# A change to a kernel

A Trainium2 kernel in Tile. Each change is traced through the code before it is run; then its result is given, and at the end why.

## The inputs

From the reference program:

~~~python
D_MODEL = 2048
BATCH = 1
SEQ = 256
DEPTH = 2
N_MIXERS = 2
N_A = (DEPTH + 1) // 2
N_B = DEPTH // 2
S5_WIDTH = D_MODEL
S5_GROUP = 16
S5_GROUPS = S5_WIDTH // S5_GROUP
S5_STATE = 64
S5_DT_MIN = 1e-3
S5_DT_MAX = 1e-1
LRU_WIDTH = ((4 * D_MODEL // 3 + 255) // 256) * 256
LRU_BLOCKS = 16
LRU_BLOCK = LRU_WIDTH // LRU_BLOCKS
LRU_C = 8.0
CONV_WIDTH = 4
FFN_HIDDEN = ((8 * D_MODEL // 3 + 255) // 256) * 256
N_MOD = 6
EPS = 1e-6
kernel_name = "adaln_hybrid_s5_rglru_swiglu"
~~~

The reference program's inputs, by name, type and shape:

~~~text
x: float32 [1, 256, 2048]
c: float32 [1, 2048]
norm_g: float32 [2, 2, 2048]
w_ada: float32 [2, 2048, 12288]
b_ada: float32 [2, 12288]
s5_w_in: float32 [1, 2048, 2048]
s5_lam_re: float32 [1, 128, 64]
s5_lam_im: float32 [1, 128, 64]
s5_log_dt: float32 [1, 128]
s5_b_re: float32 [1, 128, 64, 16]
s5_b_im: float32 [1, 128, 64, 16]
s5_c_re: float32 [1, 128, 16, 64]
s5_c_im: float32 [1, 128, 16, 64]
s5_d: float32 [1, 2048]
s5_w_glu: float32 [1, 2048, 4096]
lru_w_in: float32 [1, 2048, 5632]
lru_conv_w: float32 [1, 4, 1, 2816]
lru_conv_b: float32 [1, 2816]
lru_w_rg: float32 [1, 16, 176, 176]
lru_b_rg: float32 [1, 2816]
lru_w_ig: float32 [1, 16, 176, 176]
lru_b_ig: float32 [1, 2816]
lru_lam: float32 [1, 2816]
lru_w_out: float32 [1, 2816, 2048]
ffn_w_gu: float32 [2, 2048, 11264]
ffn_w_down: float32 [2, 5632, 2048]
final_g: float32 [2048]
~~~

## The kernel

This version passes the check below. Parts that the changes do not touch are left out, as marked.

~~~python
import math
from contextlib import ExitStack
import numpy as np
import concourse.bass as bass
import concourse.tile as tile
from concourse import mybir
from concourse._compat import with_exitstack
from concourse.masks import make_identity
F32 = mybir.dt.float32
F32R = mybir.dt.float32r
I32 = mybir.dt.int32
AF = mybir.ActivationFunctionType
ALU = mybir.AluOpType
ADD, SUB, MUL = ALU.add, ALU.subtract, ALU.mult
PSUM = bass.MemoryType.PSUM
P = 128
T = 256
MAGIC = 12582912.0
LOG2E = 1.4426950408889634
LN2_HI = 0.693359375
LN2_LO = -2.12194440e-4
TWO_PI_A = 6.28125
TWO_PI_B = 0.0019350051879882812
TWO_PI_C = 2.0 * math.pi - TWO_PI_A - TWO_PI_B
PI_LIM = 3.1415925
def bc(ap, axis, n):
    ap = ap.unsqueeze(axis)
    shape = list(ap.shape)
    shape[axis] = n
    return ap.to_broadcast(shape)
def exp_ops(nc, tmp, out, z):
# ... lines 32 to 35 left out
    v.tensor_scalar(kf, zc, LOG2E, MAGIC, MUL, ADD)
    v.tensor_scalar(kf, kf, MAGIC, None, SUB)
    v.scalar_tensor_tensor(r, kf, -LN2_HI, zc, MUL, ADD)
    v.scalar_tensor_tensor(r, kf, -LN2_LO, r, MUL, ADD)
    yield
    cs = [1.0 / math.factorial(i) for i in range(8)]
    v.tensor_scalar(p, r, cs[7], None, MUL)
    for i in range(6, 0, -1):
        v.scalar_tensor_tensor(p, p, cs[i], r, ADD, MUL)
    v.tensor_scalar(p, p, 1.0, None, ADD)
    yield
    v.tensor_scalar(h, kf, 0.5, MAGIC, MUL, ADD)
    v.tensor_scalar(h, h, MAGIC, None, SUB)
    v.tensor_tensor(kf, kf, h, SUB)
    v.tensor_scalar(e1, h, 127.0, 8388608.0, ADD, MUL)
    v.tensor_scalar(e2, kf, 127.0, 8388608.0, ADD, MUL)
# ... lines 52 to 54 left out
class S5:
    def __init__(self, nc, const, gen, ps, lam, bcd, ident):
        self.nc, self.const, self.gen, self.ps = nc, const, gen, ps
        self.lam, self.bcd, self.ident = lam, bcd, ident
        self.work = None
        self.gt = {}
        self.bct = {}
    def load(self):
        self.lam_t = self.const.tile([P, 4, 64], F32, name="s5lam")
        self.nc.sync.dma_start(self.lam_t, self.lam)
    def load_bc(self, t):
        if t < 16:
            bct = self.gen.tile([P, 4, 4, 16], F32, tag="bct", bufs=2, name=f"bct{t}")
            self.nc.sync.dma_start(bct, self.bcd[t])
            self.bct[t] = bct
    def prep(self, w):
        nc, c = self.nc, self.const
        v, s = nc.vector, nc.scalar
        N = 64
        lr, li, ldt = (self.lam_t[:, i] for i in range(3))
        self.dsk = self.lam_t[:, 3]
        self.ag = c.tile([P, 2, N, 4], F32, name="s5ag")
        self.al = c.tile([P, 3, N, 5], F32, name="s5al")
        self.dec = c.tile([P, N], F32, name="s5dec")
        self.ph = c.tile([P, 2, 2, N, 8], F32, name="s5ph")
        self.gs = c.tile([P, 2, 4, 4, 32], F32, name="s5gs")
        self.ls = [c.tile([P, 2, 4, 5, 32], F32, name=f"s5ls{i}") for i in range(4)]
        self.d0 = [c.tile([P, 4, 64], F32, name=f"s5d0{i}") for i in range(2)]
        self.T = [c.tile([P, 4, 4, 32], F32, name=f"s5T{i}") for i in range(3)]
        self.id4 = c.tile([P, 32], F32, name="s5id")
# ... lines 85 to 87 left out
        for i in range(2):
            nc.gpsimd.memset(self.d0[i], 0.0)
        for i in range(3):
            nc.gpsimd.memset(self.T[i], 0.0)
        for q in range(4):
            v.tensor_copy(self.id4[32 * q:32 * q + 32], self.ident[32 * q:32 * q + 32, 32 * q:32 * q + 32])
        def one(nm):
            return w.tile([P, N], F32, tag=nm, name=nm)
        def two(nm):
            return w.tile([P, 2, N], F32, tag=nm, name=nm)
        mm = w.tile([P, 2, N, 4], F32, name="prm")
        nn = w.tile([P, 2, N, 4], F32, name="prn")
        ext = [mm.rearrange("p i n k -> p (i n k)")[:, N * i:N * i + N] for i in range(7)]
        def cmul(o, a, b):
            k = a.shape[3] if len(a.shape) == 4 else 0
            m, n = (mm[:, :, :, 0:k], nn[:, :, :, 0:k]) if k else (mm[:, :, :, 0], nn[:, :, :, 0])
            def wide(x):
                if not k:
                    return bc(x, 1, 2)
                return bc(x, 2, k)
            if k:
                for i in range(2):
                    v.tensor_tensor(m[:, i], a[:, i], wide(b[:, 0]), MUL)
                    v.tensor_tensor(n[:, i], a[:, i], wide(b[:, 1]), MUL)
            else:
                v.tensor_tensor(m, a, wide(b[:, 0]), MUL)
                v.tensor_tensor(n, a, wide(b[:, 1]), MUL)
            v.tensor_tensor(o[:, 0], m[:, 0], n[:, 1], SUB)
            v.tensor_tensor(o[:, 1], m[:, 1], n[:, 0], ADD)
        def normalise(a):
            m = mm[:, :, :, 0]
            v.tensor_tensor(m, a, a, MUL)
            v.tensor_tensor(m[:, 0], m[:, 0], m[:, 1], ADD)
            v.tensor_scalar(m[:, 0], m[:, 0], -0.5, 1.5, MUL, ADD)
            v.tensor_tensor(a, a, bc(m[:, 0], 1, 2), MUL)
        dt, z, th, mag = one("dt"), one("z"), one("th"), one("mag")
        yield from exp_ops(nc, ext, dt, ldt)
# ... lines 125 to 127 left out
        v.tensor_scalar(k, th, 1.0 / (2 * math.pi), MAGIC, MUL, ADD)
        v.tensor_scalar(k, k, MAGIC, None, SUB)
        v.scalar_tensor_tensor(r, k, -TWO_PI_A, th, MUL, ADD)
        v.scalar_tensor_tensor(r, k, -TWO_PI_B, r, MUL, ADD)
# ... lines 132 to 142 left out
        a1 = two("a1")
        v.tensor_tensor(a1, e, bc(mag, 1, 2), MUL)
        v.memset(self.ag[:, 0, :, 3], 1.0)
        v.memset(self.ag[:, 1, :, 3], 0.0)
# ... lines 147 to 153 left out
        nr, den, u1, u2 = r, k, z, th
        v.tensor_scalar(nr, a1[:, 0], -1.0, None, ADD)
        v.tensor_tensor(den, lr, lr, MUL)
        v.tensor_tensor(u1, li, li, MUL)
# ... lines 158 to 165 left out
        v.tensor_tensor(u2, nr, li, MUL)
        v.tensor_tensor(u1, u1, u2, SUB)
        v.tensor_tensor(f[:, 1], u1, den, MUL)
        yield
        for tau, pw in ((1, a1), (2, a2), (3, a3), (4, a4)):
            cmul(self.al[:, 0:2, :, tau], f, pw)
        v.tensor_scalar(self.al[:, 2], self.al[:, 1], -1.0, None, MUL)
        q1 = dt
        v.tensor_tensor(q1, mag, mag, MUL)
# ... lines 175 to 201 left out
    def gen_gl(self, t):
        if t >= 16:
            return
        nc, g = self.nc, self.gen
        e = nc.gpsimd
        bct = self.bct.pop(t)
        sl = slice(4 * t, 4 * t + 4)
        B = [bct[:, i] for i in range(2)]
        C = [bct[:, 2 + i] for i in range(2)]
        m = [g.tile([P, 4, 5, 16], F32, tag=f"gm{i}", bufs=1, name=f"gm{i}_{t}") for i in range(2)]
        def prod(out, a, pw, n):
            e.tensor_tensor(out[:, :, 0:n], bc(a, 2, n), bc(pw, 3, 16), MUL)
        agr, agi = self.ag[:, 0, sl], self.ag[:, 1, sl]
        alr, ali, aln = (self.al[:, i, sl] for i in range(3))
        for ri in range(2):
            for h in range(2):
                pp = slice(64 * h, 64 * h + 64)
                nc.scalar.activation(self.gs[pp, ri, :, 3, 16 * h:16 * h + 16], B[ri][pp], AF.Copy)
        for (x, pr, pi, dst, n, op1, pi2, op2) in (
                (C, alr, ali, self.ls[t % 4], 5, SUB, aln, SUB),
                (B, agr[:, :, 0:3], agi[:, :, 0:3], self.gs, 3, SUB, agi[:, :, 0:3], ADD)):
            for ri, (u, w_, op) in enumerate(((pr, pi, op1), (pi2, pr, op2))):
                prod(m[0], x[0], u, n)
                prod(m[1], x[1], w_, n)
                for h in range(2):
                    pp = slice(64 * h, 64 * h + 64)
                    e.tensor_tensor(dst[pp, ri, :, 0:n, 16 * h:16 * h + 16], m[0][pp, :, 0:n], m[1][pp, :, 0:n], op)
    def gen_p(self, t):
        if t >= 16:
            return
        nc, g = self.nc, self.gen
        sl = slice(4 * t, 4 * t + 4)
        pt = g.tile([P, 2, 4, 8, 8], F32, tag="pt", bufs=3, name=f"pt{t}")
        lo = [bc(self.ph[:, i, 0, sl], 2, 8) for i in range(2)]
        hi = [bc(self.ph[:, i, 1, sl], 3, 8) for i in range(2)]
        e = nc.vector if self.work else nc.gpsimd
        for i in range(2):
            if self.work:
                pm = self.work.tile([P, 2, 4, 8, 8], F32, tag="sm", bufs=1, name=f"pm{i}_{t}")
            else:
                pm = g.tile([P, 2, 4, 128], F32, tag="G", bufs=2, name=f"pm{i}_{t}")
                pm = pm[:, :, :, 0:64].rearrange("p i r (a b) -> p i r a b", a=8)
            e.tensor_tensor(pm[:, 0], lo[0], hi[i], MUL)
            e.tensor_tensor(pm[:, 1], lo[1], hi[1 - i], MUL)
            e.tensor_tensor(pt[:, i], pm[:, 0], pm[:, 1], ADD if i else SUB)
        d0 = self.d0[t % 2]
        nc.scalar.activation(d0[:, :, 1:64], bc(self.dec[:, sl], 2, 63), AF.Copy)
        self.gt.setdefault(t, {}).update(pt=pt, d0=d0)
    def gen2(self, t):
        if t >= 16:
            return []
        nc, g = self.nc, self.gen
        gs, ls = self.gs, self.ls[t % 4]
        d = self.gt.setdefault(t, {})
        d["T"] = T4 = self.T[t % 3]
        def tr(i):
            if i == 0:
                d["G"] = g.tile([P, 2, 4, 128], F32, tag="G", bufs=2, name=f"G{t}")
            pg = self.ps.tile([P, 4, 128], F32, tag="pg", bufs=1, name=f"pg{t}_{i}")
            for r in range(4):
                nc.tensor.transpose(pg[:, r], gs[:, i, r], self.ident)
            nc.scalar.activation(d["G"][:, i], pg, AF.Copy)
        def tt():
            d["tp"] = pt = self.ps.tile([P, 4, 32], F32, tag="pt", bufs=1, name=f"pt{t}")
            for i in range(2):
                for r in range(4):
                    nc.tensor.matmul(pt[32 * r:32 * r + 32], gs[:, i, r, 3], ls[:, i, r, 0:4], start=(i == 0),
                                     stop=(i == 1), tile_position=(0, 32 * r), skip_group_check=True)
            nc.vector.scalar_tensor_tensor(pt[:, 0], self.id4, self.dsk[:, 4 * t:4 * t + 1], pt[:, 0], MUL, ADD)
        def ev(q):
            for r in range(4):
                nc.scalar.activation(T4[32 * q:32 * q + 32, r, q:4], d["tp"][32 * r:32 * r + 32, 0:4 - q], AF.Copy)
        return [lambda: tr(0), tt, lambda: tr(1)] + [lambda q=q: ev(q) for q in range(4)]
    def u2(self, t, u):
        nc = self.nc
        U = self.work.tile([P, 4, 64], F32, tag="U2", bufs=2, name=f"U2_{t}")
        for r in range(4):
            for q in range(4):
                nc.scalar.activation(U[32 * q:32 * q + 32, r], u[32 * r:32 * r + 32, 64 * q:64 * q + 64], AF.Copy)
        self.gt[t]["U"] = U
    def states(self, t):
        if not 0 <= t < 16:
            return []
        nc, w = self.nc, self.work
        v = nc.vector
        d = self.gt[t]
        G, U = d["G"], d["U"]
        st = {}
        def mm(i, rr):
            if i == 0 and rr == 0:
                st["pv"] = self.ps.tile([P, 2, 4, 64], F32, tag="pv", bufs=1, name=f"pv{t}")
            for r in (rr, rr + 1):
                nc.tensor.matmul(st["pv"][:, i, r], G[:, i, r], U[:, r], start=True, stop=True)
        def chain():
            pt = d["pt"].rearrange("p i r a b -> p i (r a b)")
            d0 = d["d0"].rearrange("p r n -> p (r n)")
            vv = st["pv"].rearrange("p i r n -> p i (r n)")
            def wt(nm):
                return w.tile([P, 2, T], F32, tag=nm, bufs=1, name=f"{nm}_{t}")
            m, n, k = wt("sm"), wt("sn"), wt("sk")
            v.tensor_tensor(m, vv, bc(pt[:, 0], 1, 2), MUL)
            v.tensor_tensor(n, vv, bc(pt[:, 1], 1, 2), MUL)
            v.tensor_tensor(m[:, 0], m[:, 0], n[:, 1], ADD)
            v.tensor_tensor(m[:, 1], m[:, 1], n[:, 0], SUB)
            for i in range(2):
                v.tensor_tensor_scan(k[:, i], d0, m[:, i], 0.0, MUL, ADD)
            S = w.tile([P, 2, 4, 64], F32, tag="S", bufs=1, name=f"S_{t}")
            s_ = S.rearrange("p i r n -> p i (r n)")
            v.tensor_tensor(m, k, bc(pt[:, 0], 1, 2), MUL)
            v.tensor_tensor(n, k, bc(pt[:, 1], 1, 2), MUL)
            v.tensor_tensor(s_[:, 0], m[:, 0], n[:, 1], SUB)
            v.tensor_tensor(s_[:, 1], m[:, 1], n[:, 0], ADD)
            d["S"] = S
        return [lambda i=i, r=r: mm(i, r) for i in range(2) for r in (0, 2)] + [chain]
    def outs(self, t, done):
        if t < 0:
            return []
        nc = self.nc
        d = self.gt[t]
        ls = self.ls[t % 4]
        st = {}
        def out(r):
            U, S, T4 = d["U"], d["S"], d["T"]
            if r == 0:
                st["py"] = self.ps.tile([P, 4, 64], F32, tag="py", bufs=1, name=f"py{t}")
            py = st["py"]
            nc.tensor.matmul(py[:, r], T4[:, r], U[:, r], start=True, stop=False, skip_group_check=True)
            for j in range(2):
                nc.tensor.matmul(py[:, r, 1:64], ls[:, j, r, 1:5], S[:, j, r, 0:63],
                                 start=False, stop=(j == 1), skip_group_check=True)
        def fin(q):
            for r in range(4):
                done(t, r, q, st["py"][32 * q:32 * q + 32, r])
            if q == 3:
                del self.gt[t]
        return [lambda r=r: out(r) for r in range(4)] + [lambda q=q: fin(q) for q in range(4)]
class Stream:
    def __init__(self, nc, raw, spl, items, nraw, npiece, cond, condz, ones, raw_mod):
        self.nc, self.raw, self.spl = nc, raw, spl
        self.items, self.nraw, self.npiece = items, nraw, npiece
        self.cond, self.condz, self.ones, self.mod = cond, condz, ones, raw_mod
        self.loaded = 0
        self.done = 0
        self.tiles = {}
        self.pieces = []
        self.live = 0
        self.part = 0
        self.ps = None
        self.ew = None
        self.bank = None
        self.rows = None
    def load(self, upto):
        while self.loaded < min(upto, len(self.items)):
            kind, ap, n = self.items[self.loaded]
            t = self.raw.tile([P, 2048], F32, tag="raw", name=f"raw{self.loaded}")
            nk = n if kind == "w" else 16
            self.nc.sync.dma_start(t[:, 0:nk * P], ap)
            self.tiles[self.loaded] = t
            self.loaded += 1
    def step(self):
        nc = self.nc
        i = self.done
        self.load(i + self.nraw)
        kind, _, n = self.items[i]
        t = self.tiles[i]
        if kind != "w":
            getattr(self, "ada_" + kind)(t, n)
            self.done += 1
            return
        h = (n + 1) // 2
        a, b = ((0, h), (h, n))[self.part]
        k = b - a
        wh = self.spl.tile([P, 8, P], F32R, tag="wh", name=f"wh{i}_{a}")
        wl = self.spl.tile([P, 8, P], F32R, tag="wl", name=f"wl{i}_{a}")
        src = t[:, a * P:b * P]
        dh = wh[:, 0:k].rearrange("p k m -> p (k m)")
        nc.scalar.activation(dh, src, AF.Copy)
        nc.vector.tensor_tensor(wl[:, 0:k].rearrange("p k m -> p (k m)"), src, dh.bitcast(F32), SUB)
        for j in range(k):
            self.pieces.append((wh[:, j], wl[:, j], j == k - 1))
        self.live += 1
        self.part += 1
        if self.part == 2:
            self.part = 0
            self.done += 1
    def ada_a(self, t, n):
        self.nc.vector.tensor_tensor_reduce(t, t, self.cond, 1.0, 0.0, MUL, ADD, self.mod[:, n:n + 1])
    def ada_p(self, t, n):
        nc = self.nc
        q = n % 4
        if q == 0:
            self.bank = self.ps.tile([P, 512], F32, tag="pa", bufs=1, name=f"pa{n}")
        for c in range(4):
            nc.tensor.matmul(self.bank[32 * c:32 * c + 32], self.condz[:, 4 * q + c], t[:, 512 * c:512 * c + 512],
                             start=(q == 0), stop=(q == 3), tile_position=(0, 32 * c), skip_group_check=True)
        if q == 1:
            self.rows_out()
        if q == 3:
            rows = self.ew.tile([P, 512], F32, tag="par", bufs=1, name=f"par{n}")
            nc.scalar.activation(rows, self.bank, AF.Copy)
            self.rows = (rows, n)
    ada_q = ada_p
    def rows_out(self):
        if self.rows:
            nc, (rows, n) = self.nc, self.rows
            pc = self.ps.tile([P, 4], F32, tag="pc", bufs=1, name=f"pc{n}")
            for j in range(4):
                nc.tensor.matmul(pc[:, j:j + 1], rows[:, j * P:j * P + P], self.ones[:, 0:1], start=True, stop=True)
            nc.vector.tensor_copy(self.mod[:, n - 3:n + 1], pc)
            self.rows = None
    def fill(self, n):
        while n and self.done < len(self.items) and self.items[self.done][0] == "q":
            self.step()
            n -= 1
    def upto(self, n):
        while self.done < n:
            self.step()
    def ahead(self, n=1000):
        while n and self.done < len(self.items):
            kind = self.items[self.done][0]
            if kind == "q" or kind == "w" and self.live >= self.npiece:
                return
            self.step()
            n -= 1
    def next(self):
        if not self.pieces:
            self.ahead()
        self.cur = self.pieces.pop(0)
        return self.cur[0], self.cur[1]
    def used(self):
        if self.cur[2]:
            self.live -= 1
            self.ahead()
    def take(self, n):
        while len(self.pieces) < n:
            self.step()
        out, self.pieces = self.pieces[:n], self.pieces[n:]
        return out
    def free(self, n):
        self.live -= n
        self.ahead()
class Model:
    def __init__(self, ctx, tc, d, out):
        self.ctx, self.tc, self.nc, self.d, self.out = ctx, tc, tc.nc, d, out
        self.side = []
    def pump(self, n=1):
        while self.side and n:
            try:
                next(self.side[0])
                n -= 1
            except StopIteration:
                self.side.pop(0)
    def mac(self, bank, w, x, first, last):
        mm = self.nc.tensor.matmul
        wh, wl = w
        if first:
            mm(bank, wh, x, start=True, stop=False, skip_group_check=True)
            mm(bank[:, 0], wl, x[:, 0], start=False, stop=False, skip_group_check=True)
        else:
            mm(bank[:, 0], wl, x[:, 0], start=False, stop=False, skip_group_check=True)
            mm(bank, wh, x, start=False, stop=last, skip_group_check=True)
    def product(self, ps, rhs, nk, name):
        bank = self.bank(ps, name)
        for k in range(nk):
            self.mac(bank, self.st.next(), rhs(k), k == 0, k == nk - 1)
            self.st.used()
        return bank
    def product2(self, banks, rhs, nk=16, n=16, after={}):
        for k in range(nk):
            if k % n == 0:
                w = self.st.take(2 * n)
            for i in range(2):
                self.mac(banks[i], w[n * i + k % n][0:2], rhs(k), k == 0, k == nk - 1)
            if w[k % n][2]:
                self.st.free(2)
            for f in after.get(k, ()):
                f()
    def bank(self, ps, name):
        return ps.tile([P, 2, T], F32, tag="mm", name=name)
    def halves(self, pool, bank, dst, name):
        nc = self.nc
        lo = pool.tile([P, T], F32, tag="evlo", bufs=2, name=f"lo_{name}")
        nc.scalar.activation(lo, bank[:, 1], AF.Copy)
        nc.vector.tensor_tensor(dst, bank[:, 0], lo, ADD)
    def split(self, dst, src):
        self.nc.scalar.activation(dst[:, 0], src, AF.Copy)
        self.nc.vector.tensor_tensor(dst[:, 1], src, dst[:, 0].bitcast(F32), SUB)
    def mods(self, layer, which):
        b = layer * 96 + which * 16
        m = self.mod[:, b:b + 16]
        self.nc.vector.tensor_tensor(m, self.modr[:, b:b + 16], self.bada[:, b:b + 16], ADD)
        return m
    def scale(self, layer, which):
        sc = self.mods(layer, 3 * which + 1)
        self.sh = self.mods(layer, 3 * which)
        self.gsc = self.gscs[:, layer, which]
        self.nc.vector.scalar_tensor_tensor(self.gsc, sc, 1.0, self.ng[:, 2 * layer + which], ADD, MUL)
    def sq_add(self, k):
        nc = self.nc
        if k == 0:
            nc.scalar.activation(self.acc, self.X[:, k], AF.Square)
            return
        sq = self.sqp.tile([P, T], F32, tag="sq", bufs=2, name=f"sq{k}")
        nc.scalar.activation(sq, self.X[:, k], AF.Square)
        if k < 15:
            nc.vector.tensor_tensor(self.acc, self.acc, sq, ADD)
        self.sq = sq
    def norm_stat(self, ps, name):
        nc = self.nc
        var = self.ew.tile([P, 2], F32, tag="var", bufs=1, name=f"var_{name}")
        rs = self.ew.tile([P, 2], F32, tag="rs", bufs=1, name=f"rs_{name}")
        banks = [ps.tile([P, 2, T], F32, tag="nrm", bufs=2, name=f"nrm{h}_{name}") for h in range(2)]
        for h in range(2):
            nc.tensor.matmul(banks[h][:, 0, 0:1], self.acc[:, h * P:h * P + P], self.ones[:, 0:1],
                             start=True, stop=False)
        yield
        for h in range(2):
            nc.tensor.matmul(banks[h][:, 0, 0:1], self.sq[:, h * P:h * P + P], self.ones[:, 0:1],
                             start=False, stop=True)
            nc.vector.tensor_scalar(var[:, h:h + 1], banks[h][:, 0, 0:1], 1.0 / 2048.0, 1e-6, MUL, ADD)
        nc.gpsimd.tensor_tensor(rs, var, self.mhalf, ALU.pow)
        yield
        dg = self.ew.tile([P, 2, P], F32, tag="dgn", bufs=1, name=f"dgn_{name}")
        bank = ps.tile([P, 2, T], F32, tag="nrm", bufs=2, name=f"nrb_{name}")
        for h in range(2):
            nc.vector.tensor_scalar(dg[:, h], self.ident, rs[:, h:h + 1], None, MUL)
            nc.tensor.matmul(bank[:, 0, h * P:h * P + P], self.ones, dg[:, h], start=True, stop=True)
        self.rs = bank[:, 0]
    def norm_apply(self, rs, name):
        nc, st = self.nc, self.st
        ts = {}
        def scaled(k):
            ts[k] = self.ew.tile([P, T], F32, tag="nt1", bufs=4, name=f"nt{name}_{k}")
            nc.scalar.activation(ts[k], self.X[:, k], AF.Copy, scale=self.gsc[:, k:k + 1])
        rsb = self.ew.tile([P, T], F32, tag="rsb", bufs=1, name=f"rsb_{name}")
        for k in (1, 3, 5):
            scaled(k)
        nc.scalar.activation(rsb, rs, AF.Copy)
        def norm(k):
            if k >= 16:
                return
            if k % 2:
                nc.gpsimd.tensor_tensor(ts[k], ts[k], rsb, MUL)
            else:
                ts[k] = self.ew.tile([P, T], F32, tag="nt0", bufs=2, name=f"nt{name}_{k}")
                nc.vector.scalar_tensor_tensor(ts[k], self.X[:, k], self.gsc[:, k:k + 1], rs, MUL, MUL)
            nc.scalar.activation(self.H[:, k, 0], ts[k], AF.Identity, bias=self.sh[:, k:k + 1])
        def low(k):
            nc.vector.scalar_tensor_tensor(self.H[:, k, 1], ts[k], self.sh[:, k:k + 1],
                                           self.H[:, k, 0].bitcast(F32), ADD, SUB)
        norm(0)
        norm(1)
        norm(2)
        scaled(7)
        for k in range(0, 16, 2):
            low(k)
            norm(k + 3)
            norm(k + 4)
            low(k + 1)
            if k + 9 < 16:
                scaled(k + 9)
            if k == 2:
                st.rows_out()
    def modulate(self, ps, name):
        st = self.st
        st.ps, st.ew = ps, self.ew
        stat = self.norm_stat(ps, name)
        next(stat)
        st.fill(2)
        next(stat)
        st.fill(2)
        st.ahead(1)
        next(stat, None)
        st.ahead(1)
        self.norm_apply(self.rs, name)
    def rhs_h(self, k):
        return self.H[:, k]
    def ffn(self, layer, perm, nxt):
        nc, tc = self.nc, self.tc
        with ExitStack() as c:
            hp = c.enter_context(tc.tile_pool(name=f"ffn{layer}", bufs=1))
            ps = c.enter_context(tc.tile_pool(name=f"ffnps{layer}", bufs=4, space=PSUM))
            self.ew = hp
            self.modulate(ps, f"f{layer}")
            hid = hp.tile([P, 22, 2, T], F32R, name=f"hid{layer}")
            for half in range(2):
                for j in range(22):
                    nm = f"{layer}_{half}_{j}"
                    if j == 0 and half == 0:
                        bg, bu = self.bank(ps, f"g{nm}"), self.bank(ps, f"u{nm}")
                        self.product2((bg, bu), self.rhs_h)
                    else:
                        bg = self.product(ps, self.rhs_h, 16, f"g{nm}")
                        bu = self.product(ps, self.rhs_h, 16, f"u{nm}")
                    g = hp.tile([P, T], F32, tag="g", bufs=2, name=f"gs{nm}")
                    u = hp.tile([P, T], F32, tag="u", bufs=2, name=f"us{nm}")
                    self.halves(hp, bg, g, f"g{nm}")
                    nc.scalar.activation(g, g, AF.Silu)
                    self.halves(hp, bu, u, f"u{nm}")
                    nc.vector.tensor_tensor(u, g, u, MUL)
                    self.split(hid[:, j], u)
# ... lines 603 to 607 left out
                for m in range(16):
                    nm = f"{layer}_{half}_{m}"
                    bd = self.product(ps, lambda k: hid[:, k], 22, f"d{nm}")
                    x = self.X[:, m]
                    t = hp.tile([P, T], F32, tag="dt", bufs=2, name=f"dt{nm}")
# ... lines 613 to 623 left out
    def s5_layer(self):
        nc, tc, d = self.nc, self.tc, self.d
        st = self.st
        Y = self.X
        with ExitStack() as c:
            const = c.enter_context(tc.tile_pool(name="s5c", bufs=1))
            gen = c.enter_context(tc.tile_pool(name="s5g", bufs=1))
            s5ps = c.enter_context(tc.tile_pool(name="s5ps", bufs=1, space=PSUM))
            s5 = S5(nc, const, gen, s5ps, d["s5lam"], d["s5bc"], self.ident)
            s5.load()
            s5.load_bc(0)
            s5.load_bc(1)
            with tc.tile_pool(name="s5prep", bufs=1) as pw, tc.tile_pool(name="nps0", bufs=1, space=PSUM) as ps:
                st.ps, st.ew, self.ew = ps, pw, pw
                stat = self.norm_stat(ps, "s5")
                prep = s5.prep(pw)
                for i in range(32):
                    st.step()
                    if i == 3:
                        nc.sync.dma_start(self.X, d["x"])
                    next(prep, None)
                    if i == 18:
                        for _ in prep:
                            pass
                        s5.gen_gl(0)
                        s5.gen_p(0)
                        s5.load_bc(2)
                    if i == 22:
                        for f in s5.gen2(0):
                            f()
                        s5.gen_gl(1)
                    if 9 <= i < 25:
                        self.sq_add(i - 9)
                    if i in (25, 27):
                        next(stat)
                    if i == 28:
                        next(stat, None)
                        for k in range(16):
                            nc.vector.tensor_tensor(self.X[:, k], self.X[:, k], self.rs, MUL)
                st.rows_out()
                self.scale(0, 0)
            s5.work = c.enter_context(tc.tile_pool(name="s5w", bufs=1))
            mm = c.enter_context(tc.tile_pool(name="s5mm", bufs=2, space=PSUM))
            st.ps, st.ew = mm, s5.work
            nts = [s5.work.tile([P, 2, T], F32, tag=nm, bufs=1, name=f"{nm}_n") for nm in ("sm", "sn", "sk")]
            for k in range(16):
                t = nts[k // 2 % 3][:, k % 2]
                x, gsc, sh = self.X[:, k], self.gsc[:, k:k + 1], self.sh[:, k:k + 1]
                nc.scalar.activation(self.H[:, k, 0], x, AF.Identity, bias=sh, scale=gsc)
                nc.vector.tensor_scalar(t, x, gsc, sh, MUL, ADD)
                nc.vector.tensor_tensor(self.H[:, k, 1], t, self.H[:, k, 0].bitcast(F32), SUB)
                if k in (0, 5):
                    st.ahead(1)
            nc.sync.dma_start(self.cond, d["c"].to_broadcast([P, 2048]))
            def gelu(t, r, q, py):
                nc.scalar.activation(Y[32 * r:32 * r + 32, t, 64 * q:64 * q + 64], py, AF.Gelu_apprx_tanh)
            cut = [0]
            def upto(n):
                for k in range(cut[0], n):
                    self.split(self.H[:, k], Y[:, k])
                cut[0] = max(n, cut[0])
            for t in range(16):
                fill = s5.outs(t - 2, gelu) + s5.states(t - 1) + s5.gen2(t + 1)
                bank = mm.tile([P, 2, T], F32, tag="mm", name=f"in{t}")[:, 0]
                for k in range(16):
                    wh, wl = st.next()
                    h = self.H[:, k]
                    nc.tensor.matmul(bank, wh, h[:, 0], start=(k == 0), stop=False)
                    nc.tensor.matmul(bank, wh, h[:, 1], start=False, stop=False)
                    nc.tensor.matmul(bank, wl, h[:, 0], start=False, stop=(k == 15))
                    st.used()
                    if t == 15 and k > 3:
                        upto(k - 3)
                    n = -(-len(fill) // (16 - k))
                    for f in fill[:n]:
                        f()
                    fill = fill[n:]
                s5.u2(t, bank)
                s5.gen_p(t + 1)
                s5.gen_gl(t + 2)
                s5.load_bc(t + 3)
                if t == 0:
                    nc.scalar.activation(self.cond, self.cond, AF.Silu)
            def rhs(k):
                if k < 14:
                    upto(14)
                return self.H[:, k]
            out14, st15, out15 = s5.outs(14, gelu), s5.states(15), s5.outs(15, gelu)
            after = {3: st15, 5: out14 + [lambda: upto(15)], 13: out15 + [lambda: upto(16), st.rows_out]}
            banks = [mm.tile([P, 2, T], F32, tag="mm", name=f"glu{i}") for i in range(2)]
            self.product2(banks, rhs, after=after)
            g1 = self.mods(0, 2)
            v, g = self.acc, s5.work.tile([P, 2, T], F32, tag="sm", bufs=1, name="gg0")
            lo = s5.work.tile([P, 2, T], F32, tag="sn", bufs=1, name="lo0")
            for i, o in enumerate((v, g[:, 0])):
                nc.scalar.activation(lo[:, i], banks[i][:, 1], AF.Copy)
                nc.vector.tensor_tensor(o, banks[i][:, 0], lo[:, i], ADD)
            nc.scalar.activation(g[:, 0], g[:, 0], AF.Sigmoid)
            nc.vector.scalar_tensor_tensor(v, v, g1[:, 0:1], g[:, 0], MUL, MUL)
        with ExitStack() as c:
            wk = c.enter_context(tc.tile_pool(name="glu", bufs=1))
            ps = c.enter_context(tc.tile_pool(name="glups", bufs=4, space=PSUM))
            nc.scalar.dma_start(self.X, d["x"])
            for m in range(1, 16):
                bv = self.product(ps, self.rhs_h, 16, f"v{m}")
                bg = self.product(ps, self.rhs_h, 16, f"gt{m}")
                if m == 1:
                    nc.vector.tensor_tensor(self.X[:, 0], self.X[:, 0], self.acc, ADD)
                    self.sq_add(0)
                if m == 15:
                    self.scale(0, 1)
                v = wk.tile([P, T], F32, tag="v", bufs=2, name=f"vv{m}")
                g = wk.tile([P, T], F32, tag="g", bufs=2, name=f"gg{m}")
# ... lines 737 to 742 left out
    def lru_prep(self, const, pw):
        nc, d, v = self.nc, self.d, self.nc.vector
        self.prm = prm = const.tile([P, 8, 22], F32, name="lrup")
        nc.sync.dma_start(prm, d["lruv"])
        self.nh = const.tile([P, 2, 22], F32, name="lrunh")
        self.hb = const.tile([P, 2, 22], F32, name="lruhb")
        yield
        v.tensor_scalar(self.hb, prm[:, 5:7], 0.5, None, MUL)
        lam = prm[:, 7]
        z, w, q, sm, a = (pw.tile([P, 22], F32, name=f"lp{i}") for i in range(5))
        v.tensor_scalar(z, lam, -1.0, None, MUL)
        v.tensor_tensor(a, lam, z, ALU.min)
        yield from exp_ops(nc, [pw.tile([P, 22], F32, name=f"lex{i}") for i in range(7)], w, a)
        v.tensor_scalar(q, w, 2.0, None, ADD)
        v.reciprocal(q, q)
        v.tensor_tensor(w, w, q, MUL)
        v.tensor_tensor(q, w, w, MUL)
        yield
        v.tensor_scalar(sm, q, 1.0 / 17, None, MUL)
        for i in range(15, 1, -2):
            v.scalar_tensor_tensor(sm, sm, 1.0 / i, q, ADD, MUL)
        yield
        v.tensor_scalar(sm, sm, 1.0, 2.0, ADD, MUL)
        v.tensor_tensor(sm, sm, w, MUL)
        v.scalar_tensor_tensor(sm, z, 0.0, sm, ALU.max, ADD)
        v.tensor_scalar(self.nh[:, 0], sm, -2.0, None, MUL)
        v.tensor_scalar(self.nh[:, 1], sm, -4.0, None, MUL)
    def lru_layer(self):
        nc, tc, d = self.nc, self.tc, self.d
        v, s, e = nc.vector, nc.scalar, nc.gpsimd
        with ExitStack() as c:
            big = c.enter_context(tc.tile_pool(name="lrub", bufs=1))
            ps = c.enter_context(tc.tile_pool(name="lrups", bufs=4, space=PSUM))
            prm = self.prm
            xb = big.tile([P, 22, T], F32, name="xb")
            xr = [big.tile([P, T + 4], F32, name=f"xr{i}") for i in range(2)]
            for i in range(2):
                v.memset(xr[i][:, 0:4], 0.0)
            with tc.tile_pool(name="lrun", bufs=1) as nw, tc.tile_pool(name="lrunps", bufs=1, space=PSUM) as nps:
                self.ew = nw
                self.modulate(nps, "lru")
            rps = c.enter_context(tc.tile_pool(name="lrurps", bufs=2, space=PSUM))
            wk = c.enter_context(tc.tile_pool(name="lruw", bufs=1))
            offs = [0]
            for j in range(22):
                offs.append(offs[-1] + len(lru_ks(j)))
            wri = {}
            def load_ri(j):
                if j < 22:
                    n = offs[j + 1] - offs[j]
                    wri[j] = wk.tile([P, 4, 2, P], F32, tag="wri", bufs=2, name=f"wri{j}")
                    nc.sync.dma_start(wri[j][:, 0:n], d["lruri"][:, offs[j]:offs[j + 1]])
            load_ri(0)
            load_ri(1)
            R = [dict() for _ in range(22)]
            G = [dict() for _ in range(22)]
            def wt(nm, j, bufs):
                return wk.tile([P, T], F32, tag=nm, bufs=bufs, name=f"{nm}{j}")
            def r0(j):
                ks = lru_ks(j)
                w = wri.pop(j)
                R[j]["ps"] = rps.tile([P, 2, T], F32, tag="ri", bufs=2, name=f"ri{j}")
                for i in range(2):
                    for a, k in enumerate(ks):
                        nc.tensor.matmul(R[j]["ps"][:, i], w[:, a, i], xb[:, k],
                                         start=(a == 0), stop=(a == len(ks) - 1))
                load_ri(j + 2)
            def r1(j):
                r = R[j]
                for nm in ("tr", "ti", "tau", "ex"):
                    r[nm] = wt(nm, j, 4 if nm != "tr" else 2)
                for i, nm in enumerate(("tr", "ti")):
                    s.activation(r[nm], r["ps"][:, i], AF.Tanh, bias=self.hb[:, i, j:j + 1], scale=0.5)
                for i, (nm, f) in enumerate((("tau", AF.Tanh), ("ex", AF.Exp))):
                    n = self.nh[:, i, j:j + 1]
                    s.activation(r[nm], r["tr"], f, bias=n, scale=n)
            def r2(j):
                r = R[j]
                r["a"] = wt("av", j, 4)
                tau, ex, a = r["tau"], r["ex"], r["a"]
                v.tensor_scalar(ex, ex, 0.5, 0.5, MUL, ADD)
                v.scalar_tensor_tensor(r["ti"], r["ti"], 1.0, xb[:, j], ADD, MUL)
                v.scalar_tensor_tensor(a, tau, -1.0, ex, ADD, MUL)
                v.scalar_tensor_tensor(ex, a, 2.0, ex, ADD, MUL)
                v.scalar_tensor_tensor(a, tau, 1.0, ex, ADD, MUL)
            def r3(j):
                if j % 2 == 0:
                    return
                for i in (j - 1, j):
                    s.activation(R[i]["tau"], R[i]["tau"], AF.Sqrt, scale=-1.0)
                for i in (j - 1, j):
                    r = R[i]
                    e.tensor_tensor(r["ti"], r["ti"], r["ex"], MUL)
                    e.tensor_tensor(r["tau"], r["tau"], r["ti"], MUL)
            def r4(j):
                if j % 2 == 0:
                    return
                for i in (j - 1, j):
                    v.tensor_tensor_scan(xb[:, i], R[i]["a"], R[i]["tau"], 0.0, MUL, ADD)
                    R[i].clear()
            def g0(j):
                G[j]["ps"] = self.product(ps, self.rhs_h, 16, f"lg{j}")
            def g1(j):
                G[j]["g"] = wt("gl", j, 3)
                self.halves(wk, G[j]["ps"], G[j]["g"], f"lg{j}")
            def g2(j):
                s.activation(G[j]["g"], G[j]["g"], AF.Gelu_apprx_tanh)
            def g3(j):
                v.tensor_tensor(xb[:, j], G[j]["g"], xb[:, j], MUL)
                G[j].clear()
                if j < 6:
                    self.split(dst[j], xb[:, j])
            ext = big.tile([P, 6, 2, T], F32R, name="yext")
            dst = [ext[:, k] for k in range(6)] + [self.H[:, k] for k in range(16)]
            def x0(j):
                if j < 2:
                    bank = first[j]
                else:
                    bank = self.product(ps, self.rhs_h, 16, f"xb{j}")
                x = xr[j % 2]
                self.halves(wk, bank, x[:, 4:], f"xb{j}")
                s.activation(xb[:, j], x[:, 4:], AF.Identity, bias=prm[:, 4, j:j + 1], scale=prm[:, 3, j:j + 1])
                for q in range(2, -1, -1):
                    v.scalar_tensor_tensor(xb[:, j], x[:, 1 + q:1 + q + T], prm[:, q, j:j + 1], xb[:, j], MUL, ADD)
# ... lines 867 to 874 left out
            def y(k):
                while ys[0] < min(k + 6, 22):
                    self.split(dst[ys[0]], xb[:, ys[0]])
                    ys[0] += 1
                return dst[k]
# ... lines 880 to 882 left out
            for m in range(16):
                if m == 14:
                    self.scale(1, 1)
                bd = wo[m] if m < 2 else self.product(ps, lambda k: dst[k], 22, f"wo{m}")
                x = self.X[:, m]
                t = wk.tile([P, T], F32, tag="dt", bufs=2, name=f"dto{m}")
# ... lines 889 to 892 left out
    def run(self):
        nc, tc, ctx, d = self.nc, self.tc, self.ctx, self.d
        const = ctx.enter_context(tc.tile_pool(name="const", bufs=1))
        main = ctx.enter_context(tc.tile_pool(name="main", bufs=1))
        raw = ctx.enter_context(tc.tile_pool(name="raw", bufs=NRAW))
        spl = ctx.enter_context(tc.tile_pool(name="spl", bufs=NPIECE))
        self.ident = const.tile([P, P], F32, name="ident")
        make_identity(nc, self.ident)
        self.ones = const.tile([P, P], F32, name="ones")
        nc.vector.memset(self.ones, 1.0)
        self.mhalf = const.tile([P, 2], F32, name="mhalf")
        nc.vector.memset(self.mhalf, -0.5)
        condz = const.tile([P, 16, 32], F32, name="condz")
        nc.vector.memset(condz, 0.0)
        condt = const.tile([P, 16], F32, name="condt")
        nc.sync.dma_start(condt, d["ct"])
        nc.scalar.activation(condz[:, :, 0], condt, AF.Silu)
        self.bada = const.tile([P, 192], F32, name="bada")
        self.ng = const.tile([P, 5, 16], F32, name="ng")
        self.modr = const.tile([P, 192], F32, name="modr")
        self.mod = const.tile([P, 192], F32, name="mod")
        self.gscs = const.tile([P, 2, 2, 16], F32, name="gscs")
        self.acc = const.tile([P, T], F32, name="acc")
        self.sqp = const
        cond = main.tile([P, 2048], F32, name="cond")
        self.X = main.tile([P, 16, T], F32, name="X")
        self.H = main.tile([P, 16, 2, T], F32R, name="H")
        def ada(a, b):
            return [(KINDS[n], d["wada"][n], n) for n in range(a, b)]
        def mix(w, a, num, den=1, lead=0):
            o, a = [], list(a)
            acc = 0
            for i, x in enumerate(w):
                o.append(x)
                acc += num if i >= lead else 0
                while a and acc >= den:
                    o.append(a.pop(0))
                    acc -= den
            return o + a
# ... lines 932 to 946 left out
        self.st = Stream(nc, raw, spl, items, NRAW, NPIECE, cond, condz, self.ones, self.modr)
# ... lines 948 to 952 left out
        with ExitStack() as c:
            lp = c.enter_context(tc.tile_pool(name="lrup", bufs=1))
            self.side.append(self.lru_prep(lp, lp))
            self.ffn(0, True, (1, 0))
            self.lru_layer()
        self.ffn(1, False, None)
        with ExitStack() as c:
            self.ew = c.enter_context(tc.tile_pool(name="fin", bufs=1))
            ps = c.enter_context(tc.tile_pool(name="finps", bufs=1, space=PSUM))
            for _ in self.norm_stat(ps, "fin"):
                pass
            for k in range(16):
                o = self.ew.tile([P, T], F32, tag="o", bufs=4, name=f"o{k}")
                nc.vector.scalar_tensor_tensor(o, self.X[:, k], self.ng[:, 4, k:k + 1], self.rs, MUL, MUL)
                nc.sync.dma_start(self.out[k], o)
NRAW = 4
NPIECE = 4
KINDS = "p" * 32 + "ppppaaaappppaaaappppaaaapppp" + "a" * 20 + "q" * 4 + "a" * 56 + "q" * 4 + "a" * 32 + "q" * 4 + "a" * 12
def lru_ks(j):
    b0, b1 = (128 * j) // 176, (128 * j + 127) // 176
    return list(range((176 * b0) // 128, (176 * (b1 + 1) - 1) // 128 + 1))
@with_exitstack
def trunk(ctx, tc, d, out):
    with tc.manual_schedule():
        Model(ctx, tc, d, out).run()
def lay_out(i):
    def blocks(w, nk):
        K, M = w.shape
        return w.reshape(K // (P * nk), nk, P, M // P, P).transpose(3, 0, 2, 1, 4).reshape(-1, P, nk * P)
    def pair(w, nk):
        b = blocks(w, nk)
        h = b.shape[0] // 2
        return np.stack([b[:h], b[h:]], 1).reshape(b.shape)
    def cols(a):
        a = a.reshape(a.shape[:-1] + (a.shape[-1] // P, P))
        return np.moveaxis(a, -1, 0)
# ... lines 989 to 1000 left out
    o["bada"] = cols(i["b_ada"]).reshape(P, 192)
    o["gains"] = cols(np.concatenate([i["norm_g"].reshape(4, 2048), i["final_g"][None]], 0))
    o["s5win"] = blocks(i["s5_w_in"][0], 16)
    o["s5glu"] = pair(i["s5_w_glu"][0], 16)
    def states(a):
        return a.reshape(64, 2, 64).transpose(1, 2, 0).reshape(P, 64)
    ldt = np.broadcast_to(i["s5_log_dt"][0][:, None], (P, 64))
    dsk = np.repeat(i["s5_d"][0].reshape(16, P).T, 4, axis=1)
    o["s5lam"] = np.stack([states(i["s5_lam_re"][0]), states(i["s5_lam_im"][0]), states(ldt), dsk], 1)
    def group(a):
        return a.reshape(16, 4, 2, 64, 16).transpose(0, 2, 3, 1, 4).reshape(16, P, 4, 16)
# ... lines 1012 to 1033 left out
def kernel(**inputs):
# ... lines 1035 to 1038 left out
    for name, a in lay_out({k: np.asarray(v) for k, v in inputs.items()}).items():
        arrays[f"in_{name}"] = a
        d[name] = nc.dram_tensor(f"in_{name}", a.shape, mybir.dt.from_np(a.dtype), kind="ExternalInput").ap()
    out = nc.dram_tensor("out_0_dram", (16, P, T), F32, kind="ExternalOutput").ap()
# ... lines 1043 to 1045 left out
    y = np.asarray(r.results[0]["out_0_dram"]).reshape(2048, T)
    return np.ascontiguousarray(y.T)[None]
~~~

## The check

Each version is built for the chip and then run in the instruction-level simulator with its race detector on. The run must end, and the outputs must be finite and agree with the reference within bounds. A version can fail by a data race, a semaphore race, a deadlock, NaN or inf, wrong values, a read of memory that it has not written, or a refusal by the build. The simulator fills memory that was never written with NaN and refuses most reads of bytes that still belong to an earlier tile. Tile gives a tile its slot at its first write; tiles of one tag take their slots in the order in which the code first writes them, while other ready work may be reordered; a deadlock over slots is found when the kernel is built. The race detector takes semaphore waits and drains, with what follows from them, as order. Queue order serves between TensorE's matmuls and transposes, except in the row-tile case below; on another engine it does not order a compute instruction's write after an earlier compute instruction's read, whatever the distance. It also counts as data races, when nothing orders them, two engines on one PSUM bank and 32-partition quadrant, reads included; two matmuls from different row tiles of one tiling mode into one bank and quadrant; and two Pool instructions in which different Q7 cores both read or both write the same 16 partitions, the cores being counted from each operand's start partition. A wait on an engine's compute instruction covers its earlier compute instructions. Most reads of SBUF or PSUM bytes last written under another tensor's name are refused, padding included.

## Change 1, to the kernel above

~~~diff
--- before.py
+++ after.py
@@ -249,7 +249,7 @@
         self.gt.setdefault(t, {}).update(pt=pt, d0=d0)
     def gen2(self, t):
         if t >= 16:
-            return []
+            return [lambda: None] * 4
         nc, g = self.nc, self.gen
         gs, ls = self.gs, self.ls[t % 4]
         d = self.gt.setdefault(t, {})
@@ -271,17 +271,17 @@
         def ev(q):
             for r in range(4):
                 nc.scalar.activation(T4[32 * q:32 * q + 32, r, q:4], d["tp"][32 * r:32 * r + 32, 0:4 - q], AF.Copy)
-        return [lambda: tr(0), tt, lambda: tr(1)] + [lambda q=q: ev(q) for q in range(4)]
+        return [lambda: tr(0), tt, lambda: tr(1), lambda: [ev(q) for q in range(4)]]
     def u2(self, t, u):
         nc = self.nc
-        U = self.work.tile([P, 4, 64], F32, tag="U2", bufs=2, name=f"U2_{t}")
+        U = self.work.tile([P, 4, 64], F32, tag="U2", bufs=3, name=f"U2_{t}")
         for r in range(4):
             for q in range(4):
                 nc.scalar.activation(U[32 * q:32 * q + 32, r], u[32 * r:32 * r + 32, 64 * q:64 * q + 64], AF.Copy)
         self.gt[t]["U"] = U
     def states(self, t):
-        if not 0 <= t < 16:
-            return []
+        if t < 0:
+            return [lambda: None] * 5
         nc, w = self.nc, self.work
         v = nc.vector
         d = self.gt[t]
@@ -305,7 +305,7 @@
             v.tensor_tensor(m[:, 1], m[:, 1], n[:, 0], SUB)
             for i in range(2):
                 v.tensor_tensor_scan(k[:, i], d0, m[:, i], 0.0, MUL, ADD)
-            S = w.tile([P, 2, 4, 64], F32, tag="S", bufs=1, name=f"S_{t}")
+            S = w.tile([P, 2, 4, 64], F32, tag="S", bufs=2, name=f"S_{t}")
             s_ = S.rearrange("p i r n -> p i (r n)")
             v.tensor_tensor(m, k, bc(pt[:, 0], 1, 2), MUL)
             v.tensor_tensor(n, k, bc(pt[:, 1], 1, 2), MUL)
@@ -315,7 +315,7 @@
         return [lambda i=i, r=r: mm(i, r) for i in range(2) for r in (0, 2)] + [chain]
     def outs(self, t, done):
         if t < 0:
-            return []
+            return [lambda: None] * 5
         nc = self.nc
         d = self.gt[t]
         ls = self.ls[t % 4]
@@ -334,7 +334,7 @@
                 done(t, r, q, st["py"][32 * q:32 * q + 32, r])
             if q == 3:
                 del self.gt[t]
-        return [lambda r=r: out(r) for r in range(4)] + [lambda q=q: fin(q) for q in range(4)]
+        return [lambda r=r: out(r) for r in range(4)] + [lambda: [fin(q) for q in range(4)]]
 class Stream:
     def __init__(self, nc, raw, spl, items, nraw, npiece, cond, condz, ones, raw_mod):
         self.nc, self.raw, self.spl = nc, raw, spl
@@ -346,8 +346,8 @@
         self.pieces = []
         self.live = 0
         self.part = 0
-        self.ps = None
-        self.ew = None
+        self.ps = self.ew = None
+        self.tag = "par"
         self.bank = None
         self.rows = None
     def load(self, upto):
@@ -397,7 +397,7 @@
         if q == 1:
             self.rows_out()
         if q == 3:
-            rows = self.ew.tile([P, 512], F32, tag="par", bufs=1, name=f"par{n}")
+            rows = self.ew.tile([P, 2, T], F32, tag=self.tag, bufs=1, name=f"par{n}").rearrange("p a b -> p (a b)")
             nc.scalar.activation(rows, self.bank, AF.Copy)
             self.rows = (rows, n)
     ada_q = ada_p
@@ -564,7 +564,7 @@
                 st.rows_out()
     def modulate(self, ps, name):
         st = self.st
-        st.ps, st.ew = ps, self.ew
+        st.ps, st.ew, st.tag = ps, self.ew, "par"
         stat = self.norm_stat(ps, name)
         next(stat)
         st.fill(2)
@@ -664,7 +664,7 @@
                 self.scale(0, 0)
             s5.work = c.enter_context(tc.tile_pool(name="s5w", bufs=1))
             mm = c.enter_context(tc.tile_pool(name="s5mm", bufs=2, space=PSUM))
-            st.ps, st.ew = mm, s5.work
+            st.ps, st.ew, st.tag = mm, s5.work, "sk"
             nts = [s5.work.tile([P, 2, T], F32, tag=nm, bufs=1, name=f"{nm}_n") for nm in ("sm", "sn", "sk")]
             for k in range(16):
                 t = nts[k // 2 % 3][:, k % 2]
@@ -677,13 +677,17 @@
             nc.sync.dma_start(self.cond, d["c"].to_broadcast([P, 2048]))
             def gelu(t, r, q, py):
                 nc.scalar.activation(Y[32 * r:32 * r + 32, t, 64 * q:64 * q + 64], py, AF.Gelu_apprx_tanh)
+            late = []
             cut = [0]
             def upto(n):
                 for k in range(cut[0], n):
                     self.split(self.H[:, k], Y[:, k])
                 cut[0] = max(n, cut[0])
             for t in range(16):
-                fill = s5.outs(t - 2, gelu) + s5.states(t - 1) + s5.gen2(t + 1)
+                o, a, g = s5.outs(t - 2, gelu), s5.states(t - 1), s5.gen2(t + 1)
+                fill = {0: late, 3: a[0:2], 4: a[2:4], 5: a[4:], 6: o[0:1], 7: o[1:2], 8: o[2:3], 9: o[3:4],
+                        10: o[4:], 11: g[0:1], 12: g[1:2], 13: g[2:3]}
+                late = g[3:]
                 bank = mm.tile([P, 2, T], F32, tag="mm", name=f"in{t}")[:, 0]
                 for k in range(16):
                     wh, wl = st.next()
@@ -694,10 +698,8 @@
                     st.used()
                     if t == 15 and k > 3:
                         upto(k - 3)
-                    n = -(-len(fill) // (16 - k))
-                    for f in fill[:n]:
+                    for f in fill.get(k, ()):
                         f()
-                    fill = fill[n:]
                 s5.u2(t, bank)
                 s5.gen_p(t + 1)
                 s5.gen_gl(t + 2)
~~~

### Trace

1. Hunks in order.
 - `gen2`: returns 4 entries instead of 7. The four `ev(q)` become one lambda, and t>=16 gives 4 no-ops.
 - `u2`: tag "U2" goes from 2 to 3 slots (1 KiB per partition each).
 - `states`: 5 no-ops for t<0, and the upper guard is gone. Tag "S" goes from 1 to 2 slots (2 KiB each).
 - `outs`: 5 entries, the four `fin` merged.
 - `Stream`: new `self.tag`. `rows` is now `[P, 2, T]` of tag `self.tag`, viewed as `[P, 512]`.
 - `modulate`: tag "par". `s5_layer`: tag "sk" with pool `s5.work`.
 - Loop: fixed table of k to work, and `late` carries the ev group into the next iteration.

2. Table indices. `a` has 5 entries (four mm, one chain), used as [0:2], [2:4], [4:]. `o` has 5, used one by one at k=6..9 and [4:] at k=10. `g` has 4, used at k=11, 12, 13 and `late`. At t=0 both `outs(-2)` and `states(-1)` give no-ops. At t=15 `gen2(16)` gives no-ops, so the unrun final `late` loses nothing. `gen2(0)` in the prep loop calls all four entries. No work is dropped.

3. Does the late `ev` lose its source? At t=7, `tt` for 8 fills `d["tp"]` (tag "pt", one slot) at k=12. The ev runs at t=8, k=0, and the next `tt` comes at t=8, k=12. T[8%3]=T[2] was last read for 5 by `outs(5)` at t=7, k=6..9, and is first needed for 8 at t=10. `gen_gl(9)` at the end of t=7 rewrites `gs` after the transposes and `tt`; ev does not read `gs`. The order is intact.

4. Does moving states before outs break S, U, G or d0? At t=7, chain writes S_6 at k=5 while `outs(5)` reads S_5 at k=6..9: two slots hold both. U_5 and U_6 are both live at t=7, with three slots available. G_8 at k=11 takes the slot of G_6, read at k=3 and 4. `gen_p(8)` rewrites d0[0] after chain(6). At t=15 `upto(12)` reads Y up to 11, finished at t=13. After the loop, `st15` comes before `out14`, and S_14 and S_15 now fit together. These are sound.

5. Operands of the new `rows`. [P,2,256] fp32 is 2 KiB, and the rearranged view is a plain 512-wide row. ACT writes it from one PSUM bank, and `rows[:, j*P:j*P+P]` is a matmul operand. Legal. Space in `s5.work`: +1 KiB for U2, +2 KiB for S, and the 2 KiB "par" tag goes away. Net growth is 1 KiB; the total cannot be formed, because some lines of prep and s5_layer are absent.

6. Who shares tag "sk"? The normalising `nts`, every chain's `k = wt("sk")` with `bufs=1`, and now `rows`. How long does a `rows` tile live? It is written at q==3 (`nc.scalar.activation(rows, self.bank, AF.Copy)`). Its readers are the matmuls in `rows_out`, called at `if q == 1:` of the next p group. From n=32, KINDS reads "ppppaaaapppp...", so rows of n=35 are read in the step for n=41, after a36..a39 and p40.

7. Can those six stream items fit between two chains? Stream steps in the t loop come from `used()`, at the end of each half: k=7 and k=15. The chain is at k=5. One w item (two halves) is freed per iteration, so an iteration handles only the ada items following one w item.
 The a items read `cond`, whose Silu is emitted at the end of t=0, so correct a items begin at t=1, k=7 or later. The p items use `st.ps`, the `mm` pool that closes with this block, and the last `rows_out` stands in `after[13]`. So n=32..59, 28 items, belong to roughly these 16 iterations plus the glu pair.
 The `mix` call lines are left out and the exact ratio is unseen. About two per w item is the scale; six or more would be needed to avoid any crossing.

8. Trial at two per iteration, rows_35 written at t=s, k=15.
 - t=s+1, k=5: chain(s) runs its multiplies, then `tensor_tensor_scan(k[:, i], ...)` first-writes the new "sk" tile. The slot still belongs to rows_35, so DVE waits for the `rows_out` matmuls.
 - These are emitted with n=41, about t=s+3 or s+4.
 - TensorE runs on. At t=s+2, k=6, `out(0)` of `outs(s)` reads `S[:, j, r, 0:63]`, which chain(s) writes after the scan. TensorE stops there.
 - `rows_out` stands behind that in the same queue, and `tc.manual_schedule()` keeps each engine's instructions in the order written.
 DVE waits for TensorE, and TensorE waits for DVE.

9. Would a denser mix, with n=41 reached by s+1, k=15, escape? The a items between are `tensor_tensor_reduce` on DVE; those emitted after the chain stand behind the blocked scan (`tc.manual_schedule()` keeps the order written). Raw tiles have NRAW=4 slots, so loads for 40 and 41 take slots that at best follow a36 and a37. The p40 matmuls then need a raw slot freed by a blocked DVE instruction. The circle closes here too, if a36 or a37 is among the items after the chain. Later pairs repeat the pattern: rows_43 to n=49, rows_51 to n=57.

10. Can another queue order free it? First writes of one tag keep code order, so k's slot cannot be given ahead of rows or skip it. The former separate tag "par" had no such tie, since no chain asked for its slot.

11. Weighing. The table, S, U, T and PSUM changes hold. The fault is `rows` held in the single "sk" slot across a chain whose S tile TensorE needs before it reaches `rows_out`. The hidden mix ratio is the one uncertainty, and the p/a order plus the k=5 chain leave little room for a ratio that escapes. A slot deadlock found at the build is forecast.

Verdict before the run: it deadlocks (chance of passing: 13 in 100).

### Result

The version deadlocked.

~~~text
DeadlockException: Deadlock detected!
Tile sk_1_1258 (needed by I-1263, InstTensorScalarPtr from kernel.py::307) is waiting for a slot of tag 'sk' of pool 's5w' (bufs=1); all of that tag's slots are held by par35_1159.
Tile raw44_1362 (needed by I-1363, InstDMACopy from kernel.py::358) is waiting for a slot of tag 'raw' of pool 'raw' (bufs=4); all of that tag's slots are held by raw40_1090, raw41_1147, raw42_1153, raw43_1280.
If the tiles on a line above must be live at the same time, raise bufs= for their tag or give some of them another tag.
  line 1045, in kernel: with tile.TileContext(nc) as tc:
~~~

## Trying a fix

Step 8 found it: `par35` holds the only "sk" slot of `s5w`, so the scan's `k` tile (`sk_1`) waits. The raw44 line is the same stall. A "par" tag restored in `s5w` costs 2048 bytes; the idle two "sq" slots cost none.

~~~diff
--- before.py
+++ after.py
@@ -398,6 +398,7 @@
             self.rows_out()
         if q == 3:
-            rows = self.ew.tile([P, 2, T], F32, tag=self.tag, bufs=1, name=f"par{n}").rearrange("p a b -> p (a b)")
-            nc.scalar.activation(rows, self.bank, AF.Copy)
+            rows = [self.ew.tile([P, T], F32, tag=self.tag, bufs=2, name=f"par{n}_{h}") for h in range(2)]
+            for h in range(2):
+                nc.scalar.activation(rows[h], self.bank[:, h * T:h * T + T], AF.Copy)
             self.rows = (rows, n)
     ada_q = ada_p
@@ -407,5 +408,6 @@
             pc = self.ps.tile([P, 4], F32, tag="pc", bufs=1, name=f"pc{n}")
             for j in range(4):
-                nc.tensor.matmul(pc[:, j:j + 1], rows[:, j * P:j * P + P], self.ones[:, 0:1], start=True, stop=True)
+                nc.tensor.matmul(pc[:, j:j + 1], rows[j // 2][:, j % 2 * P:j % 2 * P + P], self.ones[:, 0:1],
+                                 start=True, stop=True)
             nc.vector.tensor_copy(self.mod[:, n - 3:n + 1], pc)
             self.rows = None
@@ -665,5 +667,5 @@
             s5.work = c.enter_context(tc.tile_pool(name="s5w", bufs=1))
             mm = c.enter_context(tc.tile_pool(name="s5mm", bufs=2, space=PSUM))
-            st.ps, st.ew, st.tag = mm, s5.work, "sk"
+            st.ps, st.ew, st.tag = mm, self.sqp, "sq"
             nts = [s5.work.tile([P, 2, T], F32, tag=nm, bufs=1, name=f"{nm}_n") for nm in ("sm", "sn", "sk")]
             for k in range(16):
~~~

The chain no longer waits for `rows_out`. The "sq" slots are last read by `norm_stat` in the prep block and next written by `sq_add(1)`, after the flush in `after[13]`. Each group's rows are read before the next group's are written. Space stays that of the failing version, about 212512 printed bytes of about 208 KiB, so left-out tiles could overflow it. A second fault in the new table, hidden until now, is the risk. Chance of passing: 84 in 100.

The patched version passed the check.

The run confirms that moving `rows` off "sk" removes the deadlock and that the patched version fits; it was not run on a chip. The patch cures the fault and keeps the rest of the change, giving up the "sk" sharing and using two ACT copies for each group. That `sq_add(1)` writes "sq" next is likely: its call is in left-out lines. No run tested the "par" halves alone.

## Why change 1 failed

The deciding rule is that one tag's slots are given in the order of first writes and kept until the last reader. It comes from the message and the stated behaviour of Tile. Before the change `rows` had its own tag "par", whose slot no chain asked for, so the scan never waited for `rows_out`. The message lists the "raw" slots as a further stall; it does not show whether that link or the S link of step 8 closes the circle first.

On a chip. The build stops while the instructions are being ordered, so no program exists and nothing reaches a chip.

The trace in hindsight. Steps 6 and 8 decided it, and with s=1 step 8 places the blocked scan at t=2, k=5. Their counts hold on recount: six items from 35 to 41, and, in steps 5 and 7, 1 KiB net growth in `s5.work` and 28 items from 32 to 59.

Steps 7 to 9 rested on the left-out `mix` calls. "About two per w item" was a guess, and "about t=s+3 or s+4" for n=41 stays unproved. The result settles that the hidden ratio does not escape the circle. Step 8 closed it through S. The message names raw slots instead, the link that step 9 raised for a denser mix. The patched version passes with the table, S and U2 hunks untouched, which agrees with steps 2 to 4.

To carry over. When a tile is moved onto another tile's single-slot tag to save space, find its last reader in emission order, and check whether the other user first writes that tag in between on a queue that the reader or its loads depend on.
